# A change to a kernel

A Trainium2 kernel in raw Bass. Each change is traced through the code before it is run; then its result is given, and at the end why.

## The inputs

From the reference program:

~~~python
D_MODEL = 1024
BATCH = 1
SEQ = 256
DEPTH = 2
NSA_HEADS = 8
NSA_GROUPS = 2
NSA_HPG = NSA_HEADS // NSA_GROUPS
NSA_DK = 64
NSA_DV = 64
CMP_BLOCK = 32
CMP_STRIDE = 16
SLC_BLOCK = 64
N_SELECT = 16
WINDOW = 512
MLA_HEADS = 8
MLA_NOPE = 64
MLA_ROPE = 32
MLA_V = 64
MLA_Q_RANK = 384
MLA_KV_RANK = 256
ROPE_THETA = 10000.0
D_FF = 2816
N_MOD = 9
Q_BLOCK = 128
NORM_EPS = 1e-6
IN_SPLITS = (
    NSA_HEADS * NSA_DK,
    NSA_GROUPS * NSA_DK,
    NSA_GROUPS * NSA_DV,
    NSA_GROUPS * NSA_DK,
    NSA_GROUPS * NSA_DV,
    NSA_GROUPS * NSA_DK,
    NSA_GROUPS * NSA_DV,
    3 * NSA_HEADS,
    MLA_Q_RANK,
    MLA_KV_RANK,
    MLA_ROPE,
    2 * D_MODEL,
)
IN_TOTAL = sum(IN_SPLITS)
DEPTH_2 = 1
CONV_WIDTH = 512
CONV_K = 3
N_HEADS = 8
HEAD_DIM = 64
ATTN_WIDTH = N_HEADS * HEAD_DIM
N_GROUPS = 4
EXPERTS_PER_GROUP = 8
N_EXPERTS = N_GROUPS * EXPERTS_PER_GROUP
TOP_K_IN_GROUP = 2
D_EXPERT = 256
EPS = 1e-6
_drawn_inputs = setup_inputs
def setup_inputs(seed=0):
    out = dict(first_inputs(seed))
    for name, value in second_inputs(seed + 1).items():
        if name != "x":
            out[name + "_2"] = value
    return out
def setup_inputs(seed=0):
    import zlib
    import numpy as np
    out = dict(_drawn_inputs(seed))
    spreads = {}
    factors = {'cmpk_pe': 4.185,
     'mla_q_norm': 8.0,
     'mla_kv_norm': 8.0,
     'norm1_w_2': 5.949,
     'b_forget_2': 35.576,
     'q_norm_w_2': 56.18,
     'k_norm_w_2': 54.486,
     'norm2_w_2': 26.826,
     'b_router_group_2': 39.31,
     'b_router_expert_2': 52.04}
    for name, (base, spread) in spreads.items():
        noise = np.random.default_rng([zlib.crc32(name.encode()), seed]).standard_normal(out[name].shape)
        drawn = base * np.exp(spread * noise) if base else spread * noise
        out[name] = __import__('jax').numpy.asarray(drawn.astype(out[name].dtype))
    for name, factor in factors.items():
        out[name] = (out[name] * factor).astype(out[name].dtype)
    return out
~~~

## The kernel

This version passes the check below. Parts that the changes do not touch are left out, as marked.

~~~python
import numpy as np
from contextlib import ExitStack
import concourse.bass as bass
from concourse import mybir
F32 = mybir.dt.float32
F32R = mybir.dt.float32r
BF16 = mybir.dt.bfloat16
ALU = mybir.AluOpType
ACT = mybir.ActivationFunctionType
AX = mybir.AxisListType
P = 128
S = 256
# ... lines 13 to 15 left out
DEPTH = 2
# ... lines 17 to 21 left out
FFN_UNITS = D_FF // F_UNIT
# ... lines 23 to 33 left out
MIX_IN_UNITS, MERGE_UNITS = 6, 3
LAYER_UNITS = 2 * FFN_UNITS + MIX_IN_UNITS + MERGE_UNITS
HYB_IN_UNITS = 7
HYB_U0 = DEPTH * LAYER_UNITS
MOE_U0 = HYB_U0 + HYB_IN_UNITS + MERGE_UNITS
# ... lines 39 to 61 left out
def program(nc, stream, experts, ada, consts, vecs, layer_vecs, cmp_w1, fnorm, x_in, out):
    ctx = ExitStack()
    with ctx:
# ... lines 65 to 82 left out
        stat = sb("stat", [P, 112])
# ... lines 84 to 101 left out
        ones = cst[:, K_ONE:K_ONE + 128]
# ... lines 103 to 111 left out
        ss, ms, sq, rstd = stat[:, 0:2], stat[:, 2:4], stat[:, 4:6], stat[:, 6:8]
        lss, lms, lsq, lrs = stat[:, 8:12], stat[:, 12:16], stat[:, 16:20], stat[:, 20:24]
        nmax = [stat[:, 24:28], stat[:, 28:32]]
        psum_row = [stat[:, 96 + 4 * i:100 + 4 * i] for i in range(4)]
        pad = stat[:, 32:33]
        rsum, coef = stat[:, 40:44], stat[:, 44:48]
        cmax, csum, crec, ccoef = (at(11136, 16), at(11152, 16), at(11168, 16), at(11184, 16))
        nsa_gate = stat[:, 48:96].rearrange("p (t h k) -> p t h k", t=T, h=HEADS)
# ... lines 120 to 143 left out
        gates_m = [at(6656, T, 512), at(7680, T, 512), at(4096, T, 512), at(5120, T, 512)]
# ... lines 145 to 311 left out
            first_block = sp.value_load(further[0:1, 0:1], min_val=0, max_val=3 * (EXPERTS - PER_GROUP))
            with sp.If(sp.value_load(further[0:1, 1:2], min_val=0, max_val=1) > 0):
                load_first(EXPERTS // 2, first_block, True)
                load_rest(EXPERTS // 2, PER_GROUP, first_block)
                sp.wait_ge(x_ready, 2 * (3 * DEPTH + 5))
            sp.wait_ge(x_ready, 2 * (3 * DEPTH + 4))
            sp.dma_start(out.rearrange("(t p) d -> p t d", p=P), x[:, :, :]).then_inc(out_landed, 16)
            sp.wait_ge(out_landed, 16)
        @block.gpsimd
        def _(pool):
            first_pair = ADA_STEPS // 2
            def load(n, slot):
                pool.dma_start(ada_w[:, slot], ada[n]).then_inc(ada_landed[slot], 16)
            def step(pair, slot, c0, ahead):
                n = pair * 2 + slot
                w = ada_w[:, slot]
                done = (pair - first_pair) * 2 + slot
                pool.wait_ge(ada_landed[slot], (pair - first_pair) * 16 + 16)
                nc.gpsimd.tensor_tensor(w, w, c_act[:, c0:c0 + 8].unsqueeze(2).to_broadcast([P, KD, ADA_COLS]),
                                        ALU.mult).then_inc(ada_chain, 1)
                pool.wait_ge(ada_chain, done * 3 + 1)
                nc.gpsimd.tensor_tensor(w[:, 0:4], w[:, 0:4], w[:, 4:8], ALU.add).then_inc(ada_chain, 1)
                pool.wait_ge(ada_chain, done * 3 + 2)
                nc.gpsimd.tensor_tensor(w[:, 0:2], w[:, 0:2], w[:, 2:4], ALU.add).then_inc(ada_chain, 1)
                pool.wait_ge(ada_chain, done * 3 + 3)
                pool.wait_ge(mod_step, n + 1)
                nc.gpsimd.tensor_tensor(ada_sum[:, :], w[:, 0], w[:, 1], ALU.add).then_inc(ada_ready, 1)
                if ahead:
                    pool.wait_ge(ada_ready, done + 1)
                    load(n + 2, slot)
            pool.wait_ge(mod_step, ADA_STEPS + 1)
            load(ADA_STEPS, 0)
            load(ADA_STEPS + 1, 1)
            pool.wait_ge(c_ready, 1)
            c2_pair, end_pair = DEPTH * 3 * ADA_STEPS // 2, STAGES * ADA_STEPS // 2
            with pool.Fori(first_pair, c2_pair) as pair:
                for slot in range(2):
                    step(pair, slot, 0, True)
            with pool.Fori(c2_pair, end_pair - 1) as pair:
                for slot in range(2):
                    step(pair, slot, 8, True)
            for slot in range(2):
                step(end_pair - 1, slot, 8, False)
        @block.scalar
        def _(act):
            def split(u, js, order=IN_LINE):
                for j in js:
                    r = (order[j] + 3) % 3
                    act.wait_ge(landed[r], (u + (order[j] - r) // 3) * 16 + 16)
                    act.wait_ge(used[j], u + 1)
                    act.activation(w_hi[:, j * BLK:(j + 1) * BLK], raw[:, r * BLK:(r + 1) * BLK], ACT.Copy).then_inc(hi_done, 1)
            def expert_split(half, odd, js, order=LAST_BEHIND):
                for j in js:
                    place, sem_, count = expert_place(half, odd, j, order)
                    act.wait_ge(sem_, count)
                    act.wait_ge(used[j], half * 2 + (MOE_U0 + odd + 1))
                    act.activation(w_hi[:, j * BLK:(j + 1) * BLK], place, ACT.Copy).then_inc(hi_done, 1)
            def sqrt_ahead():
                act.activation(stat[:, 33:34], ones[:, 0:1], ACT.Sqrt)
            def rms_squares(q, late=None):
                for t in range(T):
                    act.wait_ge(x_ready, 2 * q + t + 1)
                    act.activation(xn[:, t], x[:, t], ACT.Square, accum_out=ss[:, t:t + 1]).then_inc(ss_done, 1)
                    act.wait_ge(ms_done, 2 * q + t + 1)
                    act.activation(sq[:, t:t + 1], ms[:, t:t + 1], ACT.Sqrt).then_inc(sq_done, 1)
                    if late is not None:
                        split(late, (t,))
            def norm(q, n, late=None):
                rms_squares(q, late)
                act.wait_ge(mod_ready, n + 1)
                for b in range(4):
                    if b % 2 == 0:
                        act.wait_ge(uT_psum, 4 * n + b + 2)
                        for k in (2 * b + 2, 2 * b + 3):
                            e = act.activation(uTf[:, k], ACC[b + 1][:, (k % 2) * S:(k % 2) * S + S], ACT.Identity,
                                               scale=modf[:, 8 + k:9 + k], bias=modf[:, k:k + 1])
                        e.then_inc(uTf_done_a, 1)
                        act.wait_ge(uTf_done_v, 2 * n + b // 2 + 1)
                    else:
                        act.wait_ge(uTf_done_a, 2 * n + b // 2 + 1)
                    act.activation(uT_hi[:, 2 * b:2 * b + 2], uTf[:, 2 * b:2 * b + 2], ACT.Copy).then_inc(uT_hi_done, 1)
                for h, g in enumerate((HT, GU[1])):
                    act.wait_ge(gate_psum, 2 * n + h + 1)
                    act.activation(gate_bc[:, h * 512:(h + 1) * 512], g[:, :], ACT.Copy).then_inc(gate_ready, 1)
            def silu(u, f):
                act.wait_ge(gu0_done, f + 1)
                act.activation(act_g[:, 0], GU[0][:, 0:F_UNIT], ACT.Silu).then_inc(silu_done, 1)
                act.wait_ge(used[1], u + 2)
                act.activation(act_g[:, 1], GU[1][:, 0:F_UNIT], ACT.Silu).then_inc(silu_done, 1)
            def h_split(f):
                act.wait_ge(hT_psum, f + 1)
                act.activation(hT_hi[:, :, :], HT[:, :].rearrange("p (f s) -> p f s", f=2), ACT.Copy).then_inc(hT_hi_done, 1)
            def ffn(u0, f0, n):
                split(u0 + 1, (0,), LAST_BEHIND)
                silu(u0, f0)
                split(u0 + 1, (1,), LAST_BEHIND)
                split(u0, (2,), LAST_BEHIND)
                with act.Fori(1, n - 1) as i:
                    h_split(f0 + i - 1)
                    split(u0 + i + 1, (0,), LAST_BEHIND)
                    silu(u0 + i, f0 + i)
                    split(u0 + i + 1, (1,), LAST_BEHIND)
                    split(u0 + i, (2,), LAST_BEHIND)
                h_split(f0 + n - 2)
                split(u0 + n, (0,), LAST_BEHIND)
                split(u0 + n - 1, (2,), LAST_UNIT)
                silu(u0 + n - 1, f0 + n - 1)
                h_split(f0 + n - 1)
                split(u0 + n, (1,))
                sqrt_ahead()
            def merge(u0, m):
                split(u0, (2,))
                split(u0 + 1, (0, 1, 2))
                split(u0 + 2, (0,))
                for b in range(4):
                    act.wait_ge(yT_psum, 4 * m + b + 1)
                    act.activation(yT_hi[:, 2 * b:2 * b + 2], YT[b][:, :].rearrange("p (k s) -> p k s", k=2), ACT.Copy).then_inc(yT_hi_done, 1)
                split(u0 + 2, (1, 2))
                sqrt_ahead()
            def job_exp(j0, jobs, j):
                kind, qt, g = jobs[j]
                nk = (qt + 1) * P
                sc = scores[j % 2]
                act.wait_ge(nmax_done, j0 + j + 1)
                for h in range(4):
                    v = sc[:, h // 2, h % 2, 0:nk]
                    e = act.activation(v, v, ACT.Exp, bias=nmax[j % 2][:, h:h + 1], accum_out=psum_row[j % 4][:, h:h + 1])
                e.then_inc(exp_done, 1)
            def jobs_run(j0, jobs, beside=lambda j: None):
                job_exp(j0, jobs, 0)
                for j, (kind, qt, g) in enumerate(jobs):
                    beside(j)
                    act.wait_ge(pt_psum, j0 + j + 1)
                    if j >= 2:
                        act.wait_ge(pv_done, j0 + j - 1)
                    act.activation(pT[j % 2][:, 0], bank[4][:, :].rearrange("p (h q) -> p h q", h=4), ACT.Copy).then_inc(pt_copied_a, 1)
                    if j + 1 < len(jobs):
                        job_exp(j0, jobs, j + 1)
            act.wait_ge(cst_landed, 32)
            act.activation(c_act[:, :], vec[:, V_C:V_C + 16], ACT.Silu).then_inc(c_ready, 1)
            for j in range(2):
                act.wait_ge(landed[j], 16)
                act.activation(w_hi[:, j * BLK:(j + 1) * BLK], raw[:, j * BLK:(j + 1) * BLK], ACT.Copy).then_inc(hi_done, 1)
            with act.Fori(0, DEPTH) as l:
                u_mix = l * LAYER_UNITS + FFN_UNITS
                norm(l * 3, l * 3)
                act.dma_start(lvec[:, :], layer_vecs[l]).then_inc(lvec_landed, 16)
                act.dma_start(cmpw[:, :, 0:CMP_STRIDE * DH], cmp_w1[l]).then_inc(lvec_landed, 16)
                ffn(l * LAYER_UNITS, l * 2 * FFN_UNITS, FFN_UNITS)
                norm(l * 3 + 1, l * 3 + 1)
                split(u_mix, (2,))
                split(u_mix + 1, (0, 1))
                act.wait_ge(w_done, l * 7 + 1)
                act.activation(proj[:, 0, 0:512], bank[0][:, :], ACT.Copy).then_inc(w_evac_a, 1)
                act.activation(proj[:, :, 512:768], bank[2][:, :].rearrange("p (t c) -> p t c", t=T), ACT.Copy).then_inc(w_evac_a, 1)
                split(u_mix + 1, (2,))
                act.wait_ge(w_evac_a, l * 9 + 2)
                act.wait_ge(w_evac_v, l * 3 + 1)
                for t in range(T):
                    act.activation(lat_squares[:, t, 0:Q_RANK], proj[:, t, C_CQ:C_CKV], ACT.Square, accum_out=lss[:, t:t + 1]).then_inc(lat_ss, 1)
                    act.activation(lat_squares[:, t, Q_RANK:], proj[:, t, C_CKV:C_KR], ACT.Square, accum_out=lss[:, 2 + t:3 + t]).then_inc(lat_ss, 1)
                act.wait_ge(lat_ms, l + 1)
                act.activation(lsq, lms, ACT.Sqrt).then_inc(lat_sq, 1)
                act.activation(nsa_gate.rearrange("p t h k -> p t (h k)"), proj[:, :, C_GN:C_KC], ACT.Sigmoid).then_inc(nsa_gate_ready, 1)
                split(u_mix + 2, (0, 1))
                act.wait_ge(w_done, l * 7 + 2)
                act.activation(proj[:, 0, 768:1280], bank[3][:, :], ACT.Copy).then_inc(w_evac_a, 1)
                act.activation(proj[:, :, 1280:1536], bank[5][:, :].rearrange("p (t c) -> p t c", t=T), ACT.Copy).then_inc(w_evac_a, 1)
                split(u_mix + 2, (2,))
                act.wait_ge(w_done, l * 7 + 3)
                act.activation(proj[:, 0, 1536:PROJ], bank[0][:, 0:184], ACT.Copy)
                act.activation(vsw[:, 0], bank[0][:, 184:440], ACT.Copy).then_inc(w_evac_a, 1)
                split(u_mix + 3, (0,))
                act.wait_ge(lvec_landed, l * 32 + 32)
                for b, cs in enumerate(((0, 1), (2, 3), (4,))):
                    act.wait_ge(cqT_psum, l * 3 + b + 1)
                    for i, c in enumerate(cs):
                        e = act.activation(cqT_hi[:, c], bank[2 + b][:, i * S:(i + 1) * S], ACT.Copy,
                                           scale=lvec[:, L_QN + c:L_QN + c + 1])
                    e.then_inc(cqT_hi_done, 1)
                for b in range(2):
                    act.wait_ge(q_psum, l * 2 + b + 1)
                    act.activation(qT[:, 2 * b:2 * b + 2], bank[5 + b][:, :].rearrange("p (c s) -> p c s", c=2), ACT.Copy,
                                   scale=DH ** -0.5).then_inc(q_ready, 1)
                act.wait_ge(ks_psum, l + 1)
                act.activation(kT[0][:, :, :], bank[0][:, :].rearrange("p (g s) -> p g s", g=2), ACT.Copy).then_inc(ks_ready, 1)
                act.wait_ge(hidc_psum, l + 1)
                act.activation(hid_cmp[:, :, 0:N_CMP], bank[4][:, 0:32].rearrange("p (k n) -> p k n", k=2)[:, :, 0:N_CMP],
                               ACT.Gelu_apprx_tanh).then_inc(hidc_ready, 1)
                act.wait_ge(cs_ready, l + 1)
                act.activation(p_cmp[:, :, 0:N_CMP], p_cmp[:, :, 0:N_CMP], ACT.Exp).then_inc(cp_exp, 1)
                for b in range(4):
                    act.wait_ge(uq_psum, l * 4 + b + 1)
                    act.activation(q_tok[:, b // 2, 4 * (b % 2):4 * (b % 2) + 4].rearrange("p h c -> p (h c)"), bank[b][:, 0:384],
                                   ACT.Copy).then_inc(uq_copied, 1)
                act.wait_ge(cp_psum, l + 1)
                act.activation(pT_cmp[:, :, :], bank[6][:, :].rearrange("p (a q) -> p a q", a=4), ACT.Copy).then_inc(cp_ready, 1)
                split(u_mix + 3, (1, 2))
                for b in range(4):
                    act.wait_ge(qm_psum, l * 4 + b + 1)
                    act.activation(qkT_m[0:QK, 0, 2 * b:2 * b + 2], bank[b][0:QK, :].rearrange("p (h s) -> p h s", h=2),
                                   ACT.Copy).then_inc(qm_ready, 1)
                def beside(j):
                    if j in JOB_SPLITS:
                        m, b = JOB_SPLITS[j]
                        split(u_mix + m, (b,))
                    if j % 3 == 2:
# ... lines 519 to 521 left out
                        for t in range(T):
                            e = act.activation(gates_m[j // 3][:, t], bank[2 + t][:, :], ACT.Sigmoid)
# ... lines 524 to 529 left out
                merge(u_mix + MIX_IN_UNITS, l)
                norm(l * 3 + 2, l * 3 + 2, late=u_mix + MIX_IN_UNITS + MERGE_UNITS)
                ffn(l * LAYER_UNITS + FFN_UNITS + MIX_IN_UNITS + MERGE_UNITS, l * 2 * FFN_UNITS + FFN_UNITS, FFN_UNITS)
            q6, n6 = 3 * DEPTH, 3 * DEPTH
            act.wait_ge(x_ready, 2 * q6 + 1)
            act.dma_start(fn_bc, fnorm).then_inc(fn_landed, 16)
            rms_squares(q6)
            norm(q6 + 1, n6)
# ... lines 538 to 564 left out
            act.activation(qk_ss, qk_ss, ACT.Sqrt).then_inc(qkn_sq, 1)
# ... lines 566 to 587 left out
            merge(um, DEPTH)
            norm(q6 + 2, n6 + 1)
# ... lines 590 to 664 left out
        def _(dve):
# ... lines 666 to 688 left out
            def modulation(n, gain=None, half=1.0):
                dve.wait_ge(mod_step, n * ADA_STEPS + ADA_STEPS + 1)
                link(V.tensor_tensor(modf[:, :], MOD[:, 0:24], vec[:, bass.ds(V_BADA + n * 24, 24)], ALU.add))
                e = V.tensor_scalar(modf[:, 8:16], modf[:, 8:16], 1.0, None, ALU.add)
                if gain is not None:
                    link(e)
                    e = V.tensor_tensor(modf[:, 8:16], modf[:, 8:16], gain, ALU.mult)
                e.then_inc(mod_ready, 1)
                for k in range(KD):
                    d = V.tensor_scalar(diag[:, k], ident, modf[:, 16 + k:17 + k], half, ALU.mult, ALU.mult)
                d.then_inc(diag_done, 1)
                dve.wait_ge(mod_ready, n + 1)
            def norm_tile(q, t):
                rms(q, t)
                V.tensor_scalar(xn[:, t], x[:, t], rstd[:, t:t + 1], None, ALU.mult).then_inc(xn_done, 1)
            def norm(q, n, tiles=range(T), late=None):
                for t in tiles:
                    norm_tile(q, t)
                for b in (0, 2):
                    dve.wait_ge(uT_psum, 4 * n + b + 1)
                    for k in (2 * b, 2 * b + 1):
                        e = V.tensor_scalar(uTf[:, k], ACC[b][:, (k % 2) * S:(k % 2) * S + S], modf[:, 8 + k:9 + k], modf[:, k:k + 1],
                                            ALU.mult, ALU.add)
                    e.then_inc(uTf_done_v, 1)
                for b in range(4):
                    dve.wait_ge(uT_hi_done, 4 * n + b + 1)
                    V.tensor_tensor(uT_lo[:, 2 * b:2 * b + 2], uTf[:, 2 * b:2 * b + 2], f32(uT_hi[:, 2 * b:2 * b + 2]),
                                    ALU.subtract).then_inc(uT_ready, 1)
                if late is not None:
                    split(late, (1,))
# ... lines 719 to 757 left out
            def merge(u0, m, stage, gates, following, between, more=True):
                split(u0, (2,))
                for t in range(T):
                    dve.wait_ge(pa_psum, 2 * m + t + 1)
                    for h in range(2):
                        e = V.tensor_tensor(y[:, t, h * 512:(h + 1) * 512], gates[h][:, t], ACC[2 * t + h][:, :], ALU.mult)
                    e.then_inc(ya_done, 1)
                    split(u0 + 1, (t,))
                for t in range(T):
                    dve.wait_ge(pb_psum, 2 * m + t + 1)
                    for h in range(2):
                        e = V.tensor_tensor(ytmp[:, t, h], gates[2 + h][:, t], ACC[2 * t + h][:, :], ALU.mult)
                    link(e)
                    yt = y[:, t].rearrange("p (h c) -> p h c", h=2)
                    V.tensor_tensor(yt, yt, ytmp[:, t], ALU.add).then_inc(y_ready, 1)
                    split(*((u0 + 1, (2,)) if t == 0 else (u0 + 2, (0,))))
                for b in range(4):
                    dve.wait_ge(yT_hi_done, 4 * m + b + 1)
                    V.tensor_tensor(yT_lo[:, 2 * b:2 * b + 2], YT[b][:, :].rearrange("p (k s) -> p k s", k=2),
                                    f32(yT_hi[:, 2 * b:2 * b + 2]), ALU.subtract).then_inc(yT_ready, 1)
                split(u0 + 2, (1,))
                following()
                split(u0 + 2, (2,))
                def rest():
                    between()
                    if more:
                        split(u0 + 3, (0,))
                x_update(stage, (used[1], u0 + 4), between=rest)
# ... lines 786 to 850 left out
            V.memset(stat[:, 0:2], 0.0).then_inc(x_ready, 2)
            modulation(0, half=0.5)
            norm_tile(0, 0)
            links_before = links[0]
            with dve.Fori(0, DEPTH) as l:
                links[:] = [0, l * CHAIN_PER_LAYER + links_before]
                u_mix = l * LAYER_UNITS + FFN_UNITS
                norm(l * 3, l * 3, (1,))
                ffn(l * LAYER_UNITS, l * 2 * FFN_UNITS, FFN_UNITS, l * 3, lambda: modulation(l * 3 + 1),
                    lambda: None)
                norm(l * 3 + 1, l * 3 + 1)
                split(u_mix, (2,))
                split(u_mix + 1, (0, 1))
                dve.wait_ge(w_done, l * 7 + 1)
                V.tensor_copy(proj[:, 1, 0:512], bank[1][:, :]).then_inc(w_evac_v, 1)
                split(u_mix + 1, (2,))
# ... lines 867 to 878 left out
                split(u_mix + 2, (0, 1))
                dve.wait_ge(w_done, l * 7 + 2)
                V.tensor_copy(proj[:, 1, 768:1280], bank[4][:, :]).then_inc(w_evac_v, 1)
                split(u_mix + 2, (2,))
# ... lines 883 to 885 left out
                split(u_mix + 3, (0,))
# ... lines 887 to 923 left out
                                ALU.subtract).then_inc(cs_ready, 1)
                H2 = ROPE // 2
                bc = [P, HEADS, H2]
                for t in range(T):
                    V.tensor_tensor(k_tok[:, t, :, NOPE:NOPE + H2], kr_a[:, t, 0:H2].unsqueeze(1).to_broadcast(bc),
                                    kr_b[:, t, H2:ROPE].unsqueeze(1).to_broadcast(bc), ALU.subtract)
                    V.tensor_tensor(k_tok[:, t, :, NOPE + H2:QK], kr_b[:, t, 0:H2].unsqueeze(1).to_broadcast(bc),
                                    kr_a[:, t, H2:ROPE].unsqueeze(1).to_broadcast(bc), ALU.add)
                dve.wait_ge(cp_exp, l + 1)
                link(V.tensor_reduce(csum, p_cmp[:, :, 0:N_CMP], AX.X, ALU.add))
                link(V.reciprocal(crec, csum))
                dve.wait_ge(nsa_gate_ready, l + 1)
                for qt in range(2):
                    g0 = nsa_gate[:, qt, :, 0].rearrange("p (i a) -> p a i", a=2)
                    cc = ccoef.rearrange("p (a q i) -> p a q i", a=2, q=2)[:, :, qt]
                    cr = crec.rearrange("p (a q i) -> p a q i", a=2, q=2)[:, :, qt]
                    e = V.scalar_tensor_tensor(cc, cr, cmp_valid[:, qt:qt + 1], g0, ALU.mult, ALU.mult)
                link(e)
                dve.wait_ge(uq_copied, l * 4 + 4)
                qr = q_tok[:, :, :, NOPE:QK]
                for t in range(T):
                    V.tensor_tensor(rope_a[:, t], qr[:, t], cos2[:, t].unsqueeze(1).to_broadcast([P, HEADS, ROPE]), ALU.mult)
                    e = V.tensor_tensor(rope_b[:, t], qr[:, t], sin2[:, t].unsqueeze(1).to_broadcast([P, HEADS, ROPE]), ALU.mult)
                link(e)
                V.tensor_tensor(q_tok[:, :, :, NOPE:NOPE + H2], rope_a[:, :, :, 0:H2], rope_b[:, :, :, H2:ROPE], ALU.subtract)
                V.tensor_tensor(q_tok[:, :, :, NOPE + H2:QK], rope_b[:, :, :, 0:H2], rope_a[:, :, :, H2:ROPE], ALU.add).then_inc(rope_done, 1)
                for t in range(T):
                    dve.wait_ge(uk_psum, l * 2 + t + 1)
                    V.tensor_copy(k_tok[:, t, :, 0:NOPE], bank[4 + t][:, :].rearrange("p (h c) -> p h c", h=HEADS)).then_inc(uk_copied, 1)
                split(u_mix + 3, (1,))
                dve.wait_ge(co_psum, l + 1)
                dve.wait_ge(rope_done, l + 1)
                oav = o_a.rearrange("p t (i a d) -> p t i a d", i=4, a=2)
                for i in range(4):
                    for qt in range(2):
                        cc = ccoef.rearrange("p (a q i) -> p a q i", a=2, q=2)[:, :, qt, i]
                        e = V.tensor_tensor(oav[:, qt, i], bank[i][:, 128 * qt:128 * qt + 128].rearrange("p (a d) -> p a d", a=2),
                                            cc.unsqueeze(2).to_broadcast([P, 2, DH]), ALU.mult)
                e.then_inc(co_done, 1)
                dve.wait_ge(co_done, l + 1)
                for t in range(T):
                    dve.wait_ge(uv_psum, l * 2 + t + 1)
                    V.tensor_copy(vm[:, t], bank[6 - 2 * t][:, :]).then_inc(uv_ready, 1)
                split(u_mix + 3, (2,))
                for b in range(4):
                    dve.wait_ge(km_psum, l * 4 + b + 1)
                    V.tensor_copy(qkT_m[0:QK, 1, 2 * b:2 * b + 2], bank[K_BANKS[b]][0:QK, :].rearrange("p (h s) -> p h s", h=2)).then_inc(km_ready, 1)
                def beside(j):
                    if j in JOB_SPLITS:
                        m, b = JOB_SPLITS[j]
                        split(u_mix + m, (b,))
                jobs_run(l * NJ, JOBS, beside)
                for b in range(4):
                    dve.wait_ge(oT_hi_done, l * 4 + b + 1)
                    V.tensor_tensor(oT_lo[b // 2][:, 2 * (b % 2):2 * (b % 2) + 2], bank[3 + b][:, :].rearrange("p (c s) -> p c s", c=2),
                                    f32(oT_hi[b // 2][:, 2 * (b % 2):2 * (b % 2) + 2]), ALU.subtract).then_inc(oT_ready, 1)
                dve.wait_ge(w_evac_a, l * 9 + 9)
                merge(u_mix + MIX_IN_UNITS, l, l * 3 + 1, gates_m, lambda: modulation(l * 3 + 2, half=0.5), lambda: norm_tile(l * 3 + 2, 0))
                norm(l * 3 + 2, l * 3 + 2, (1,), late=u_mix + MIX_IN_UNITS + MERGE_UNITS)
                ffn(l * LAYER_UNITS + FFN_UNITS + MIX_IN_UNITS + MERGE_UNITS, l * 2 * FFN_UNITS + FFN_UNITS, FFN_UNITS,
                    l * 3 + 2, lambda: modulation(l * 3 + 3, gain=vec[:, bass.ds(V_GAIN + l * 8, 8)], half=vec[:, bass.ds(V_HALF + l, 1)]),
                    lambda: None)
                norm_tile(l * 3 + 3, 0)
                assert links[0] <= CHAIN_PER_LAYER
                if links[0] < CHAIN_PER_LAYER:
                    V.memset(pad, 0.0).then_inc(chain, CHAIN_PER_LAYER - links[0])
            links[:] = [0, DEPTH * CHAIN_PER_LAYER + links_before]
            q6, n6 = 3 * DEPTH, 3 * DEPTH
            dve.wait_ge(fn_landed, 16)
            for t in range(T):
                if t > 0:
                    norm_tile(q6, t)
                dve.wait_ge(xn_done, 2 * q6 + t + 1)
                V.tensor_tensor(x[:, t], xn[:, t], fn_bc, ALU.mult).then_inc(x_ready, 1)
            dve.wait_ge(x_ready, 2 * (q6 + 2))
            norm(q6 + 1, n6)
            u = HYB_U0
            split(u, (2,))
            for m in range(HYB_IN_UNITS):
                if m + 1 < HYB_IN_UNITS:
                    split(u + m + 1, (0, 1))
                if m < 4:
                    dve.wait_ge(w_done, DEPTH * 7 + m + 1)
                    dst, c0 = (xcb, 768 * m) if m < 2 else (qkv, 768 * (m - 2))
                    V.tensor_copy(dst[:, 1, c0:c0 + 512], bank[3 * (m % 2) + 1][:, :]).then_inc(w_evac_v, 1)
                if m + 1 < HYB_IN_UNITS:
                    split(u + m + 1, (2,))
            dve.wait_ge(w_evac_a, DEPTH * 9 + 4)
            dve.wait_ge(w_evac_v, DEPTH * 3 + 2)
            V.tensor_tensor(u_tok[:, :, :], xcb[:, :, 0:512], xcb[:, :, 512:1024], ALU.mult).then_inc(u_ready, 1)
            dve.wait_ge(w_evac_a, DEPTH * 9 + 8)
            dve.wait_ge(w_evac_v, DEPTH * 3 + 4)
            qk_s = qk_ss.rearrange("p (i t h) -> p i t h", i=2, t=T)
            for i in range(2):
                v = qkv[:, :, 512 * i:512 * i + 512]
                link(V.tensor_tensor(squares[:, :, :], v, v, ALU.mult))
                link(V.tensor_reduce(qk_s[:, i], squares.rearrange("p t (h d) -> p t h d", h=HEADS), AX.X, ALU.add))
            V.tensor_scalar(qk_gain[:, 0:1], vec[:, V_QN:V_QN + 1], DH ** -0.5, None, ALU.mult)
            V.tensor_scalar(qk_ss, qk_ss, 1.0 / DH, EPS, ALU.mult, ALU.add).then_inc(qkn_ms, 1)
            dve.wait_ge(w_evac_a, DEPTH * 9 + 9)
            bf = vec[:, V_BF:V_BF + 8].unsqueeze(1).to_broadcast([P, T, 8])
            link(V.tensor_tensor(f_row[:, :, :], f_row[:, :, :], bf, ALU.add))
            V.tensor_scalar(f_cum[:, :, :], f_row[:, :, :], 0.0, None, ALU.min)
            V.scalar_tensor_tensor(f_e[:, :, :], f_row[:, :, :], -1.0, f_row[:, :, :], ALU.mult, ALU.min).then_inc(f_exp_in, 1)
            dve.wait_ge(qkn_sq, 1)
            link(V.reciprocal(qk_ss, qk_ss))
            for i in range(2):
                for t in range(T):
                    v = qkv[:, t, 512 * i:512 * i + 512].rearrange("p (h d) -> p h d", h=HEADS)
                    e = V.tensor_tensor(v, v, qk_s[:, i, t].unsqueeze(2).to_broadcast([P, HEADS, DH]), ALU.mult)
            e.then_inc(qkn_ready, 1)
            dve.wait_ge(f_exp, 1)
            V.tensor_scalar(f_l[:, :, :], f_e[:, :, :], 1.0, None, ALU.add).then_inc(f_ln_in, 1)
            dve.wait_ge(f_ln, 1)
            V.tensor_tensor(nlogf[:, :, :], f_l[:, :, :], f_cum[:, :, :], ALU.subtract).then_inc(logf_ready, 1)
            dve.wait_ge(uc_psum, 2)
            dve.wait_ge(b_psum, 1)
            V.memset(uTc[:, :, 0:2], 0.0)
            for b in range(2):
                e = V.tensor_copy(uTc[:, 2 * b:2 * b + 2, 2:S + 2], bank[4 + b][:, :].rearrange("p (c s) -> p c s", c=2))
            e.then_inc(uc_ready, 1)
            dve.wait_ge(uc_ready, 1)
            for j in range(3):
                for c in range(4):
                    w = vec[:, V_CONV + 3 * c + j:V_CONV + 3 * c + j + 1]
                    if j == 0:
                        e = V.tensor_scalar(conv[:, c], uTc[:, c, 0:S], w, None, ALU.mult)
                    else:
                        e = V.scalar_tensor_tensor(conv[:, c], uTc[:, c, j:j + S], w, conv[:, c], ALU.mult, ALU.add)
                link(e)
            for b in range(2):
                V.tensor_tensor(conv[:, 2 * b:2 * b + 2], conv[:, 2 * b:2 * b + 2],
                                bank[6 - 3 * b][:, :].rearrange("p (c s) -> p c s", c=2), ALU.mult).then_inc(ya_f32, 1)
            for b in range(2):
                dve.wait_ge(ya_hi_done, b + 1)
                V.tensor_tensor(oT_lo[0][:, 2 * b:2 * b + 2], conv[:, 2 * b:2 * b + 2], f32(oT_hi[0][:, 2 * b:2 * b + 2]),
                                ALU.subtract).then_inc(oT_ready, 1)
            dve.wait_ge(fcum_psum, 1)
            V.tensor_scalar(f_cum[:, :, :], bank[5][:, 0:16].rearrange("p (t h) -> p t h", t=T), -1.0, None, ALU.mult).then_inc(fcum_ready, 1)
            dve.wait_ge(fcum_ready, 1)
            jobs_run(DEPTH * NJ, HYB_JOBS)
            um = u + HYB_IN_UNITS
            split(um, (0, 1))
            for b in range(2):
                dve.wait_ge(oT_hi_done, DEPTH * 4 + b + 1)
                V.tensor_tensor(oT_lo[1][:, 2 * b:2 * b + 2], bank[5 + b][:, :].rearrange("p (c s) -> p c s", c=2),
                                f32(oT_hi[1][:, 2 * b:2 * b + 2]), ALU.subtract).then_inc(oT_ready, 1)
            dve.wait_ge(w_evac_a, DEPTH * 9 + 11)
            merge(um, DEPTH, n6, gate_sets_h, lambda: modulation(n6 + 1, gain=vec[:, V_N2:V_N2 + 8]),
                  lambda: norm_tile(q6 + 2, 0), more=False)
            norm(q6 + 2, n6 + 1, (1,))
            def gathered(n, i):
                dve.wait_ge(us_psum, 2 * n + 2)
                for k in range(4, KD):
                    e = V.tensor_scalar(usf[i][:, k], bank[GATHER_BANKS[i][1]][:, (k - 4) * P:(k - 3) * P], modf[:, 8 + k:9 + k], modf[:, k:k + 1],
                                        ALU.mult, ALU.add)
                e.then_inc(usf_done_v, 1)
            def gathered_lo(n, i):
                for h in range(2):
                    dve.wait_ge(us_hi_done, 2 * n + h + 1)
                    V.tensor_tensor(us_lo[i][:, 4 * h:4 * h + 4], usf[i][:, 4 * h:4 * h + 4], f32(us_hi[i][:, 4 * h:4 * h + 4]),
                                    ALU.subtract).then_inc(us_ready, 1)
            expert_split(0, 0, (0, 1), IN_LINE)
            dve.wait_ge(r_psum, 1)
            br = vec[:, V_BR:V_BR + 36].unsqueeze(1).to_broadcast([P, T, 36])
            link(V.tensor_tensor(logits[:, :, :], HT[:, 0:128].rearrange("p (t c) -> p t c", t=T)[:, :, 0:36], br, ALU.add))
            lg = logits[:, :, 0:4]
            def ranks(v, n, gt, eq, tie, rank):
                for t in range(T):
                    mine = v[:, t].unsqueeze(2).to_broadcast([P, n, n])
                    other = v[:, t].unsqueeze(1).to_broadcast([P, n, n])
                    V.tensor_tensor(gt[:, t], other, mine, ALU.is_gt)
                    e = V.tensor_tensor(eq[:, t], other, mine, ALU.is_equal)
                link(e)
                for t in range(T):
                    e = V.tensor_tensor(eq[:, t], eq[:, t], tie, ALU.mult)
                link(e)
                link(V.tensor_tensor(gt[:, :], gt[:, :], eq[:, :], ALU.add))
                link(V.tensor_reduce(rank[:, :, :], gt[:, :], AX.X, ALU.add))
            ranks(lg, 4, g_gt, g_eq, tie4, g_rank)
            V.tensor_scalar(g_sel[:, :, :], g_rank[:, :, :], 0.0, None, ALU.is_equal).then_inc(sel_ready, 1)
            link(V.tensor_reduce(g_max, lg, AX.X, ALU.max))
            V.tensor_tensor(g_exp[:, :, :], lg, g_max.unsqueeze(2).to_broadcast([P, T, 4]), ALU.subtract)
            dve.wait_ge(sel_ready, 1)
            for t in range(T):
                e = V.tensor_tensor(le_m[:, t], logits[:, t, 4:36].rearrange("p (g e) -> p g e", g=4),
                                    g_sel[:, t].unsqueeze(2).to_broadcast([P, 4, 8]), ALU.mult)
            link(e)
            dve.wait_ge(count_psum, 1)
            V.tensor_copy(g_total, GU[1][:, 0:4])
            link(V.tensor_tensor(g_cum[:, :, :], GU[1][:, 4:12].rearrange("p (t g) -> p t g", t=T), g_sel[:, :, :], ALU.mult))
            for g in range(EXPERT_GROUPS):
                for t in range(T):
                    e = V.tensor_scalar(pick[:, t, g], place_iota, g_cum[:, t, g:g + 1], None, ALU.is_equal)
                if g in (0, EXPERT_GROUPS - 1):
                    e.then_inc(pick_ready, 1)
            link(V.tensor_reduce(le_g[:, :, :], le_m.rearrange("p t g e -> p t e g"), AX.X, ALU.add))
            link(V.tensor_reduce(e_max, le_g[:, :, :], AX.X, ALU.max))
            V.tensor_tensor(e_exp[:, :, :], le_g[:, :, :], e_max.unsqueeze(2).to_broadcast([P, T, 8]), ALU.subtract).then_inc(r_exp_in, 1)
            ranks(le_g, 8, e_gt, e_eq, tie8, e_rank)
            gathered(0, 0)
            link(V.tensor_scalar(e_rank[:, :, :], e_rank[:, :, :], 2.0, None, ALU.is_lt))
            dve.wait_ge(r_exp, 1)
            V.tensor_reduce(g_sum, g_exp[:, :, :], AX.X, ALU.add)
            link(V.tensor_tensor(e_exp[:, :, :], e_exp[:, :, :], e_rank[:, :, :], ALU.mult))
            link(V.tensor_reduce(e_sum, e_exp[:, :, :], AX.X, ALU.add))
            V.reciprocal(p_sel, g_sum)
            link(V.reciprocal(e_sum, e_sum))
# ... lines 1132 to 1174 left out
            x_update(n6 + 1, (spread_done, 1), SPREAD)
            with dve.If(dve.value_load(further[0:1, 1:2], min_val=0, max_val=1) > 0):
# ... lines 1177 to 1186 left out
                x_update(n6 + 2, (spread_done, 2), SPREAD)
        @block.tensor
        def _(pe):
# ... lines 1190 to 1204 left out
            def ada_step(n, col, first=None):
# ... lines 1206 to 1208 left out
                for h in range(2):
                    m = pe.matmul(MOD[:, bass.ds(col + h, 1)], ada_sum[:, h * P:(h + 1) * P], ones[:, 0:1],
# ... lines 1211 to 1237 left out
            def norm(n, q):
                pe.wait_ge(x_ready, 2 * q + 2)
                for t in range(T):
                    pe.wait_ge(xn_done, 2 * q + t + 1)
                    for b in range(4):
                        for k in (2 * b, 2 * b + 1):
                            m = pe.transpose(ACC[b][:, (k % 2) * S + t * P:(k % 2) * S + (t + 1) * P], xn[:, t, k * P:(k + 1) * P], ident)
                        if t == T - 1:
                            m.then_inc(uT_psum, 1)
                pe.wait_ge(diag_done, n + 1)
                for h, b in enumerate((HT, GU[1])):
                    pe.matmul(b[:, :], ones, diag[:, 4 * h:4 * h + 4], start=True, stop=True).then_inc(gate_psum, 1)
# ... lines 1250 to 1310 left out
            def merge(u0, m, close2):
                u1, u2 = u0 + 1, u0 + 2
                half_product((oT_hi[0], oT_lo[0]), [(u0, k * D) for k in range(4)], {1: 0, 3: 1}, [(oT_ready, 4 * m + 2)] * T, pa_psum)
                pe.wait_ge(oT_ready, 4 * m + 4)
                half_product((oT_hi[1], oT_lo[1]), [(u0, 4 * D), (u0, 5 * D), (u1, 0), (u1, D)], {1: 2, 3: 0},
                             [(ya_done, 2 * m + t + 1) for t in range(T)], pb_psum)
                for b, t in [(b, t) for t in range(T) for b in range(3)] + [(3, t) for t in range(T)]:
                    if b != 3:
                        pe.wait_ge(y_ready, 2 * m + t + 1)
                    for k in (2 * b, 2 * b + 1):
                        e = pe.transpose(YT[b][:, (k % 2) * S + t * P:(k % 2) * S + (t + 1) * P], y[:, t, k * P:(k + 1) * P], ident)
                    if t == T - 1:
                        e.then_inc(yT_psum, 1)
                seen = {}
                for half in range(2):
                    for t in range(T):
                        for k in range(4 * half, 4 * half + 4):
                            u, off = (u1, BLK + k * D) if k < 4 else (u2, (k - 4) * D)
                            need(u, seen.setdefault(str(u), set()), off, D)
                            if t == 0 and k % 2 == 0:
                                pe.wait_ge(yT_ready, 4 * m + k // 2 + 1)
                            if (t, k) == (1, 0):
                                pe.wait_ge(yT_ready, 4 * m + 4)
                            for h in range(2):
                                e = mm3(ACC[2 * t + h][:, :], yT_hi[:, k, tok(t)], yT_lo[:, k, tok(t)], off + h * 512, 512, k == 0, k == KD - 1)
                            if (t, k) == (0, KD - 1):
                                e.then_inc(first_tile, 1)
                            elif t == T - 1 and k % 2 == 1:
                                e.then_inc(used[off // BLK], 1)
                            elif (t, k) == (T - 1, 6) and close2:
                                e.then_inc(used[2], 1)
# ... lines 1342 to 1417 left out
            with pe.Fori(0, DEPTH) as l:
                u_mix = l * LAYER_UNITS + FFN_UNITS
                norm(l * 3, l * 3)
                ffn(l * LAYER_UNITS, l * 2 * FFN_UNITS, FFN_UNITS, l * 3, l * 3 + 1)
                norm(l * 3 + 1, l * 3 + 1)
                stage = l * 3 + 2
                for m in range(2):
                    if m == 1:
                        pe.wait_ge(gate_ready, l * 6 + 4)
                    columns(u_mix + m, 768, 3 * m, stage * ADA_STEPS + 2 * m, 4 * m, stage if m == 0 else None,
# ... lines 1428 to 1430 left out
                columns(u_mix + 2, U2_COLS, 0, stage * ADA_STEPS + 4, 8, close=(0,))
# ... lines 1432 to 1494 left out
                for b in range(4):
                    for k in range(3):
                        off = UQ_OFF + k * 768 + (b % 2) * 384
                        need(u_mix + 2, seen, off, 384)
# ... lines 1499 to 1506 left out
                need(u_mix + 3, set(), 0, BLK)
# ... lines 1508 to 1544 left out
                def beside(j):
# ... lines 1546 to 1549 left out
                    for i, k in GATE_CHUNKS[j]:
                        m, off = gate_place(i, k)
                        need(u_mix + m, seen[m], off, 512)
# ... lines 1553 to 1569 left out
                merge(u_mix + MIX_IN_UNITS, l, True)
                norm(l * 3 + 2, l * 3 + 2)
                ffn(l * LAYER_UNITS + FFN_UNITS + MIX_IN_UNITS + MERGE_UNITS, l * 2 * FFN_UNITS + FFN_UNITS, FFN_UNITS, l * 3 + 2, l * 3 + 3)
            n6, u = 3 * DEPTH, HYB_U0
            norm(n6, n6 + 1)
            evac_a = [2, 4, 6, 8, 9, 10, 11]
            for m in range(HYB_IN_UNITS):
                if m == 1:
                    pe.wait_ge(gate_ready, 2 * n6 + 2)
# ... lines 1579 to 1581 left out
                columns(u + m, 768 if m < 6 else 520, 3 * (m % 2), (n6 + 1) * ADA_STEPS + 2 * m if m < 6 else None, 4 * m,
                        n6 + 1 if m == 0 else None, first_of=n6 if m == 0 else None)
# ... lines 1584 to 1606 left out
            pe.matmul(bank[5][:, 8:16], ones, nlogf[:, 0], start=True, stop=False, skip_group_check=True)
# ... lines 1608 to 1621 left out
            merge(um, DEPTH, False)
            norm(n6 + 1, n6 + 2)
            pe.wait_ge(uT_ready, 4 * n6 + 8)
            pe.wait_ge(gate_ready, 2 * n6 + 4)
# ... lines 1626 to 1632 left out
            pe.matmul(GU[1][:, 0:4], ones, g_sel[:, 0], start=True, stop=False, skip_group_check=True)
            pe.matmul(GU[1][:, 0:4], ones, g_sel[:, 1], start=False, stop=True, skip_group_check=True)
            pe.matmul(GU[1][:, 4:8], tri[:, 0:P], g_sel[:, 0], start=True, stop=True, skip_group_check=True)
            pe.matmul(GU[1][:, 8:12], ones, g_sel[:, 0], start=True, stop=False, skip_group_check=True)
# ... lines 1637 to 1743 left out
def shape_constants():
# ... lines 1745 to 1761 left out
    half = ROPE // 2
# ... lines 1763 to 1768 left out
    c[:, K_TIE8:K_TIE8 + 64] = np.tril(np.ones((8, 8)), -1).reshape(1, 64)
    c[:, K_TIE4:K_TIE4 + 16] = np.tril(np.ones((4, 4)), -1).reshape(1, 16)
# ... lines 1771 to 1875 left out
~~~

## The check

Each version is built for the chip and then run in the instruction-level simulator with its race detector on. The run must end, and the outputs must be finite and agree with the reference within bounds. A version can fail by a data race, a semaphore race, a deadlock, NaN or inf, wrong values, a read of memory that it has not written, or a refusal by the build. The simulator fills memory that was never written with NaN and refuses most reads of bytes that still belong to an earlier tile.

## Change 1, to the kernel above

~~~diff
--- before.py
+++ after.py
@@ -978,8 +978,8 @@
                     V.tensor_tensor(oT_lo[b // 2][:, 2 * (b % 2):2 * (b % 2) + 2], bank[3 + b][:, :].rearrange("p (c s) -> p c s", c=2),
                                     f32(oT_hi[b // 2][:, 2 * (b % 2):2 * (b % 2) + 2]), ALU.subtract).then_inc(oT_ready, 1)
                 dve.wait_ge(w_evac_a, l * 9 + 9)
-                merge(u_mix + MIX_IN_UNITS, l, l * 3 + 1, gates_m, lambda: modulation(l * 3 + 2, half=0.5), lambda: norm_tile(l * 3 + 2, 0))
-                norm(l * 3 + 2, l * 3 + 2, (1,), late=u_mix + MIX_IN_UNITS + MERGE_UNITS)
+                merge(u_mix + MIX_IN_UNITS, l, l * 3 + 1, gates_m, lambda: modulation(l * 3 + 2, half=0.5), lambda: None)
+                norm(l * 3 + 2, l * 3 + 2, late=u_mix + MIX_IN_UNITS + MERGE_UNITS)
                 ffn(l * LAYER_UNITS + FFN_UNITS + MIX_IN_UNITS + MERGE_UNITS, l * 2 * FFN_UNITS + FFN_UNITS, FFN_UNITS,
                     l * 3 + 2, lambda: modulation(l * 3 + 3, gain=vec[:, bass.ds(V_GAIN + l * 8, 8)], half=vec[:, bass.ds(V_HALF + l, 1)]),
                     lambda: None)
@@ -1070,8 +1070,8 @@
                                 f32(oT_hi[1][:, 2 * b:2 * b + 2]), ALU.subtract).then_inc(oT_ready, 1)
             dve.wait_ge(w_evac_a, DEPTH * 9 + 11)
             merge(um, DEPTH, n6, gate_sets_h, lambda: modulation(n6 + 1, gain=vec[:, V_N2:V_N2 + 8]),
-                  lambda: norm_tile(q6 + 2, 0), more=False)
-            norm(q6 + 2, n6 + 1, (1,))
+                  lambda: None, more=False)
+            norm(q6 + 2, n6 + 1)
             def gathered(n, i):
                 dve.wait_ge(us_psum, 2 * n + 2)
                 for k in range(4, KD):
~~~

### Trace

1. Inventory, in order. Hunk one, inside the DVE `Fori(0, DEPTH)`: the `between` argument of `merge` changes from `norm_tile(l * 3 + 2, 0)` to a function returning None. The following `norm` loses `(1,)`, so `tiles=range(T)` applies and tiles 0 and 1 are both normalised there. Hunk two makes the same move for `q6 + 2` in the hybrid merge, which has `more=False`. Both touch `ss`, `ms`, `sq`, `rstd`, `xn[:, 0]`, `x[:, 0]` and semaphores, among them `ss_done`, `ms_done`, `sq_done`, `xn_done`. No tensor, bank or shape is altered.

2. Counts. Before, tile 0 was normalised once in `rest` and tile 1 once in `norm`. After, `for t in tiles: norm_tile(q, t)` runs t=0 then t=1. The number of increments on `xn_done` and on any semaphore inside `rms` is unchanged, and each tile still runs once. If `rms` uses `link`, the number of links per layer is also the same. Only the place in the DVE stream moves.

3. New DVE order at l=0. Let F = `FFN_UNITS`; then u_mix = F, u0 = F+6, q = 2 and `late` = F+6+3 = u0+3. Inside `merge`: `split(u0 + 2, (1,))`, `following()`, `split(u0 + 2, (2,))`, then `x_update(stage, (used[1], u0 + 4), between=rest)`. `rest` now calls nothing for `between()`, then, since `more` is True, runs `split(u0 + 3, (0,))`. Only after `merge` returns does `norm_tile(2, 0)` run. The body of `x_update` is left out, but `rest` is passed into it, so `rest` precedes the later `norm` whichever tile it sits beside.

4. ACT order over the same span. `merge(u0, 0)` ends with `split(u0 + 2, (1, 2))` and `sqrt_ahead()`. Then `norm(2, 2, late=u0+3)` calls `rms_squares(2, u0+3)`. For t=0: wait `x_ready` ≥ 5; Square into `ss[:, 0:1]`, raising `ss_done`; `act.wait_ge(ms_done, 2 * q + t + 1)`, which is `ms_done` ≥ 5; Sqrt; then `split(late, (t,))`, block 0 of unit u0+3, the only printed ACT split of that block, raising `hi_done`. The `ffn` that follows starts at `split(u0 + 1, (0,), LAST_BEHIND)` of its own u0, which is one unit further.

5. Can the DVE complete `split(u0 + 3, (0,))` before ACT does its block 0? The DVE `split` body is in the left-out lines 666 to 688. The printed lines give its role: ACT writes the high part `w_hi[:, j * BLK:(j + 1) * BLK]` with `.then_inc(hi_done, 1)`, and the DVE splits the same (unit, block) pairs, as it forms `uT_lo` and `yT_lo` by subtracting the high part after a wait on it. A low part of the weights cannot be formed before its high part exists, so this split has to wait for `hi_done`.

6. Who raises `ms_done` to 5? ACT waits on it between its Square and its Sqrt. The value `ms` comes from the DVE's `rms(q, t)`, called by `norm_tile`. The `rms` body is also unprinted, but ACT has no writer of `ms`, and the name and role place it in the DVE call. In the old stream `between()` ran before `split(u0 + 3, (0,))`, so `ms_done` reached 5, ACT took its Sqrt and then split block 0. In the new stream the DVE stops at block 0's `hi_done` with `norm_tile(2, 0)` still behind it. ACT stops at `ms_done` ≥ 5 with block 0's copy still behind it. Each queue is in order, as the Trainium skill's PSUM page states for ScalarE and VectorE, so neither can step round its wait.

7. Could another producer break this cycle? PE finishes the merge product from unit u0+2, whose blocks both engines have already split, so `used` rises and does not help. Earlier `hi_done` counts belong to earlier blocks; a threshold they satisfied would let the DVE read `w_hi` too early. PE's `norm` waits for `xn_done` ≥ 5, so it stops too.

8. Does the first pass arrive here? Layer 0's first FFN and mixer are unchanged: the first `norm` keeps `(1,)`, and `norm_tile(0, 0)` still precedes the loop. The stall falls at the end of the layer 0 merge.

9. Hunk two, briefly. ACT calls `norm(q6 + 2, n6 + 1)` without `late`, and the DVE has `more=False`, so `rest` does nothing. ACT simply waits longer for `ms_done` while the DVE finishes `x_update`, whose wait `used[1]` comes from PE. No cycle forms there.

10. Weighing. The moved norm opens no new unordered access in the printed lines. The first fault is the cycle in layer 0, on every schedule: DVE on `hi_done` for unit u0+3 block 0, ACT on `ms_done` ≥ 5. The one reservation is that the DVE `split` and `rms` bodies are unprinted. The forecast is a deadlock.

Verdict before the run: it deadlocks (chance of passing: 4 in 100).

### Result

The version deadlocked.

~~~text
DeadlockException: Deadlock detected!
simulate(): machine quiescent with 8 timeline(s) still parked — deadlock:
  Core 0: DVE waits for ACT, ACT waits for DVE.
  The program has branches, so an instruction said to be still to come may never run.
  Core 0: DVE is stuck at I-3064 (TensorTensor, kernel.py:676): blocks_hi (Sem103) is 60 and must be >= 61. ACT I-692 (Activation, kernel.py:362) adds 1 on each pass of its loop, and ACT is stuck in that loop at I-1209; 132 more instructions would add to it.
  Core 0: ACT is stuck at I-1209 (Activation, kernel.py:376): ms_done (Sem130) is 4 and must be >= 5. DVE I-2186 (TensorScalarPtr, kernel.py:685) adds 1 on each pass of its loop, and DVE is stuck in that loop at I-3064; 10 more instructions would add to it.
  Core 0: SP is stuck at I-9047 (FusedRegOps, just before kernel.py:283): blocks_split (Sem104) is 60 and must be >= 61. DVE I-2222 (TensorTensor, kernel.py:676) adds 1 on each pass of its loop, and DVE is stuck in that loop at I-3064; 132 more instructions would add to it.
  Core 0: PL is stuck at I-512 (TensorTensor, kernel.py:338): mod_step (Sem126) is 37 and must be >= 38. PE I-4506 (Matmult, kernel.py:1210) adds 1 on each pass of its loop, and PE is stuck in that loop at I-6408; 31 more instructions would add to it.
  Core 0: PE is stuck at I-6408 (RegisterAlu, just before kernel.py:1244): x_ready (Sem128) is 5 and must be >= 6. DVE I-2361 (TensorTensor, kernel.py:738) adds
~~~

## Trying a fix

Step 6 names this cycle: DVE needs `blocks_hi` at 61 and ACT needs `ms_done` at 5. The lambda returning None in the looped `merge` leaves `split(u0 + 3, (0,))` ahead of `norm_tile`. The split must follow tile 0's norm. The hybrid merge has `more=False`, so it needs nothing.

~~~diff
--- before.py
+++ after.py
@@ -705,4 +705,6 @@
                 for t in tiles:
                     norm_tile(q, t)
+                    if late is not None and t == 0:
+                        split(late, (0,))
                 for b in (0, 2):
                     dve.wait_ge(uT_psum, 4 * n + b + 1)
@@ -979,5 +981,5 @@
                                     f32(oT_hi[b // 2][:, 2 * (b % 2):2 * (b % 2) + 2]), ALU.subtract).then_inc(oT_ready, 1)
                 dve.wait_ge(w_evac_a, l * 9 + 9)
-                merge(u_mix + MIX_IN_UNITS, l, l * 3 + 1, gates_m, lambda: modulation(l * 3 + 2, half=0.5), lambda: None)
+                merge(u_mix + MIX_IN_UNITS, l, l * 3 + 1, gates_m, lambda: modulation(l * 3 + 2, half=0.5), lambda: None, more=False)
                 norm(l * 3 + 2, l * 3 + 2, late=u_mix + MIX_IN_UNITS + MERGE_UNITS)
                 ffn(l * LAYER_UNITS + FFN_UNITS + MIX_IN_UNITS + MERGE_UNITS, l * 2 * FFN_UNITS + FFN_UNITS, FFN_UNITS,
~~~

`late` equals the old `u0 + 3`, so the same block is split once, in the same order among splits, after tile 0 has released ACT's Sqrt. ACT splits block 0 before tile 1's Square, and the DVE now matches that. No count changes. The new risk is `x_ready` rising for tile 1 before ACT has taken tile 0's wait. Both increments come from the DVE in order, as likely already happens after `ffn`, so this weighs little. Chance of passing: 90 in 100.

The patched version passed the check.

The run confirms that the stall is gone and that `more=False` and the split after tile 0's norm keep the other waits and counts satisfied; the patched version was not run on a chip. It cures the fault and keeps both moved norms. It gives up splitting block 0 inside `x_update`. Step 6 speaks of `hi_done` without a count; the name `blocks_hi` and the 61 are the message's. The remark on `x_ready` after `ffn` was a guess at left-out lines. The hybrid hunk was not tested alone.

## Why change 1 failed

The deciding rule comes from the code's waits together with in-order queues: an increment that another engine needs must not stand behind a wait which that engine can end only after it has received that increment. Before the change, `between()` put the tile 0 statistics ahead of `split(u0 + 3, (0,))` in `rest`. The Trainium skill's PSUM page calls the ScalarE and VectorE queues strict FIFO, so a chip would likely hang too (not run).

The trace in hindsight. The forecast was right, and steps 5 and 6 decided it. Step 7 is false in "PE's `norm` waits for `xn_done` ≥ 5, so it stops too". PE is parked earlier, at `pe.wait_ge(x_ready, 2 * q + 2)`, with `x_ready` 5 where 6 is needed. That does not alter the cycle. Steps 5 and 6 inferred the unprinted `split` and `rms` bodies from their roles, and the message bears both out by naming the DVE TensorTensor that waits on `blocks_hi` and the DVE instruction that adds to `ms_done`. Step 3 left open at which tile `x_update` calls `rest`; the same `x_ready` count suggests that it lies between the two tiles. Step 9's finding on the hybrid merge could not be seen in the first run, which stalled sooner. The patched version keeps that hunk and passes, which agrees with it.

To carry over. When a call is moved later on one in-order queue, list the waits it now falls behind, and check whether the other engine must first receive that call's increment before it can satisfy them.
